# A change to a kernel

A Trainium2 kernel in Tile. Each change is traced through the code before it is run; then its result is given, and at the end why.

## The inputs

From the reference program:

~~~python
D_MODEL = 1024
BATCH = 1
SEQ = 1024
DEPTH = 1
N_META = 16
CHUNK = 128
RET_HEADS = 4
RET_DK = 128
RET_DV = 128
DSA_HEADS = 8
DSA_DH = 64
IDX_HEADS = 8
IDX_DH = 64
TOPK_MAX = 256
D_FF = 4 * D_MODEL
N_BUCKETS = 32
MAX_DISTANCE = 128
ROPE_BASE = 10000.0
EPS = 1e-6
NEG = -1e30
RET_W = RET_HEADS * RET_DV
DSA_W = DSA_HEADS * DSA_DH
D_MIX = RET_W + DSA_W
COL_SIZES = (RET_HEADS * RET_DK, RET_HEADS * RET_DK, RET_W, RET_W,
             DSA_W, DSA_DH, DSA_DH, IDX_HEADS * IDX_DH, IDX_DH, IDX_HEADS)
D_IN = sum(COL_SIZES)
SPLIT_POINTS = tuple(int(v) for v in np.cumsum(COL_SIZES)[:-1])
kernel_name = "hymba_retention_dsa_hybrid"
_drawn_inputs = setup_inputs
def setup_inputs(seed: int = 0) -> dict:
    key = jax.random.key(seed)
    ks = jax.random.split(key, 12)
    f32 = jnp.float32
    nrm = lambda k, s: jax.random.normal(k, s, dtype=f32)
    return {
        "x": nrm(ks[0], (BATCH, SEQ, D_MODEL)),
        "meta_tokens": nrm(ks[1], (N_META, D_MODEL)),
        "norm1_w": 1.0 + 0.02 * nrm(ks[2], (DEPTH, D_MODEL)),
        "w_in": nrm(ks[3], (DEPTH, D_MODEL, D_IN)) * D_MODEL ** -0.5,
        "ret_norm_w": 1.0 + 0.02 * nrm(ks[4], (DEPTH, RET_W)),
        "q_norm_w": 1.0 + 0.02 * nrm(ks[5], (DEPTH, DSA_DH)),
        "k_norm_w": 1.0 + 0.02 * nrm(ks[6], (DEPTH, DSA_DH)),
        "rel_bias": 0.5 * nrm(ks[7], (N_BUCKETS, DSA_HEADS)),
        "w_out": nrm(ks[8], (DEPTH, D_MIX, D_MODEL)) * D_MIX ** -0.5,
        "norm2_w": 1.0 + 0.02 * nrm(ks[9], (DEPTH, D_MODEL)),
        "w_ff1": nrm(ks[10], (DEPTH, D_MODEL, D_FF)) * D_MODEL ** -0.5,
        "w_ff2": nrm(ks[11], (DEPTH, D_FF, D_MODEL)) * D_FF ** -0.5,
    }
def setup_inputs(seed=0):
    import zlib
    import numpy as np
    out = dict(_drawn_inputs(seed))
    spreads = {}
    factors = {'norm1_w': 2.797, 'ret_norm_w': 6.895, 'q_norm_w': 8.0, 'k_norm_w': 8.0, 'norm2_w': 3.298}
    for name, (base, spread) in spreads.items():
        noise = np.random.default_rng([zlib.crc32(name.encode()), seed]).standard_normal(out[name].shape)
        drawn = base * np.exp(spread * noise) if base else spread * noise
        out[name] = __import__('jax').numpy.asarray(drawn.astype(out[name].dtype))
    for name, factor in factors.items():
        out[name] = (out[name] * factor).astype(out[name].dtype)
    return out
~~~

## The kernel

This version passes the check below. Parts that the changes do not touch are left out, as marked.

~~~python
from contextlib import ExitStack
import numpy as np
import concourse.bass as bass
import concourse.tile as tile
from concourse import mybir
from concourse._compat import with_exitstack
F32 = mybir.dt.float32
F32R = mybir.dt.float32r
BF = mybir.dt.bfloat16
I32 = mybir.dt.int32
AF = mybir.ActivationFunctionType
ALU = mybir.AluOpType
PSUM = bass.MemoryType.PSUM
DRAM = bass.MemoryType.DRAM
D = 1024
T = 1024
NM = 16
NB = 8
NK = NM + T
FF = 4096
NF = FF // 128
EPS = 1e-6
BIG = 1e30
TOPK = 256
# ... lines 25 to 30 stand in the diff
    inv = (np.float32(10000.0) ** (-np.arange(64, dtype=np.float32) / np.float32(64))).astype(np.float32)
    ang = (pos[:, None] * inv[None, :]).astype(np.float64)
    cos = np.zeros((128, 9, 64), np.float32)
    sin = np.zeros((128, 9, 64), np.float32)
    for b in range(9):
        a = ang[NM + 128 * b:NM + 128 * b + 128] if b < 8 else ang[:NM]
        cos[:len(a), b] = np.cos(a)
        sin[:len(a), b] = np.sin(a)
    lg = np.log(1.0 - 2.0 ** (-5.0 - np.arange(4)))
    i = np.arange(128)
    sc = 128.0 ** -0.5
    dec = np.zeros((128, 4, 128), np.float32)
    vec = np.zeros((128, 3, 4), np.float32)
    for h in range(4):
        dec[:, h] = np.exp(-lg[h] * 128.0) * (i[None, :] >= i[:, None])
        vec[:, 0, h] = np.exp(lg[h] * (i + 1.0))
        vec[:, 1, h] = np.exp(lg[h] * (127.0 - i)) * sc
        vec[:NM, 2, h] = np.exp(lg[h] * (15.0 - i[:NM])) * sc
    gam = [float(np.exp(lg[h] * 128)) for h in range(4)]
    L = WIN + 127
# ... lines 51 to 57 left out
    ident = np.eye(128, dtype=np.float32)
    pack = np.concatenate([a.reshape(128, -1) for a in (cos, sin, dec, vec)], axis=1)
    return ident, np.ascontiguousarray(pack), hot, gam
def chunks(n, c0=0):
    k = -(-n // 512)
    out = []
    for j in range(k):
        a, b = (n * j // k) // 2 * 2, (n * (j + 1) // k) // 2 * 2
        out.append((c0 + a, b - a))
    return out
@with_exitstack
def layer(ctx, tc, x, meta, norm1_w, w_in, ret_w, q_w, k_w, rel, w_out, norm2_w, w1, w2,
          ident_d, pack_d, hot_d, out, gam, dbg=None):
    nc = tc.nc
    dbg = dbg or (lambda name, ap: None)
    const = ctx.enter_context(tc.tile_pool(name="const", bufs=1))
    wp = ctx.enter_context(tc.tile_pool(name="wp", bufs=1))
    small = ctx.enter_context(tc.tile_pool(name="small", bufs=2))
# ... lines 76 to 81 left out
    big = stage.enter_context(tc.tile_pool(name="p1", bufs=1))
    pp = ctx.enter_context(tc.tile_pool(name="pp", bufs=2, space=PSUM))
    dr = ctx.enter_context(tc.tile_pool(name="dr", bufs=1, space=DRAM))
    def psA():
        return pp.tile([128, 512], F32, tag="A", name="psA", bufs=3)
    def psB():
        return pp.tile([128, 512], F32, tag="R", name="psB", bufs=5)
    psC = psD = psB
    p2 = {}
    def page(shape, dt, name):
        return pg.tile(shape, dt, tag="pg", name=name, bufs=8)
    def page_b(shape, dt, name):
        return p2["p"].tile(shape, dt, tag="pgb", name=name, bufs=4)
    def u_page(name):
        return page([128, 4, 512], F32R, name)
    nrows = [3]
    def row(name, shape=(128, D)):
        return big.tile(list(shape), F32, tag="row", name=name, bufs=nrows[0])
    def bcast(src, n):
        return bass.AP(tensor=src.tensor, offset=src.offset, ap=[[0, 128], [1, n]])
    ident = const.tile([128, 128], F32, name="ident")
    nc.sync.dma_start(ident, ident_d)
    nrow = const.tile([128, D], F32, name="nrow", tag="nrow")
    nc.sync.dma_start(nrow, bcast(norm1_w, D))
# ... lines 106 to 111 left out
    def rsqrt(ms, k, f=1.0, P=128):
        y = small.tile([128, k], F32, name="rs_y", tag=f"rsy{k}", bufs=6)
        nc.gpsimd.tensor_tensor(y[:P], ms, epst[f][:P, :k], op=ALU.add)
        nc.gpsimd.tensor_tensor(y[:P], y[:P], nhalf[:P, :k], op=ALU.pow)
        return y
    def norm_T(src, P, dst, u=None):
        ss = small.tile([128, 1], F32, name="ss")
        if u is None:
            u = row("u")
        nc.scalar.activation(u[:P, :D], src, AF.Square, scale=D ** -0.5, accum_out=ss[:P])
        r = rsqrt(ss[:P], 1, 1.0, P)
        nc.vector.scalar_tensor_tensor(u[:P, :D], src, r[:P], nrow[:P], op0=ALU.mult, op1=ALU.mult)
        for dg in range(2):
            tp = psB().rearrange("p (a b) -> p a b", a=4)
            for a in range(4):
                d = 4 * dg + a
                nc.tensor.transpose(tp[:, a, :P], u[:P, 128 * d:128 * d + 128], ident[:P, :P])
            hi, lo = dst(dg)
            nc.scalar.activation(hi, tp[:, :, :P], AF.Copy)
            nc.vector.tensor_tensor(lo, tp[:, :, :P], hi.bitcast(F32), op=ALU.subtract)
# ... lines 132 to 134 left out
    for b in (1, 2):
        xin[b] = px.tile([128, D], F32, tag="iq", name="xt", bufs=2)
    uth, utl = [], []
    for t in range(2):
        uth.append([u_page(f"uh{t}{g}") for g in range(2)])
        utl.append([u_page(f"ul{t}{g}") for g in range(2)])
    jk = big.tile([128, 128], BF, name="jk")
    jk_top = big.tile([128, NK], BF, name="jk_top")
    jk_cnt = big.tile([128, NM + 640], BF, name="jk_cnt")
    umh = const.tile([128, 8, NM], F32R, name="umh")
    uml = const.tile([128, 8, NM], F32R, name="uml")
    def load_x(b):
        xt = xin.get(b)
        if xt is None:
            xt = row("xt")
        nc.sync.dma_start(xt[:, :D], x[128 * b:128 * b + 128, :])
# ... lines 151 to 158 stand in the diff
        if alt:
            altc[0] += 1
        (nc.vector if alt and altc[0] % 2 else nc.gpsimd).tensor_tensor(shl, raw, shp.bitcast(F32), op=ALU.subtract)
        return hi, lo
    def load_cols(src, slices, d0=0, nd=8, alt=False):
        n = sum(w for _, w in slices)
        hs, ls = [], []
        for d in range(d0, d0 + nd, 2):
            raw = wp.tile([128, 2, n], F32, tag="wr", name="wr", bufs=3)
            w = slices[0][1]
            step = slices[1][0] - slices[0][0] if len(slices) > 1 else 0
            if len(slices) > 2:
                for j in range(2):
                    a = bass.AP(tensor=src.tensor, offset=src[128 * (d + j):, slices[0][0]:].offset,
                                ap=[[src.shape[1], 128], [step, len(slices)], [1, w]])
                    nc.sync.dma_start(raw[:, j].rearrange("p (s w) -> p s w", w=w), a)
            else:
                c = 0
                for s, w in slices:
                    nc.sync.dma_start(raw[:, :, c:c + w],
                                      src[128 * d:128 * d + 256, s:s + w].rearrange("(j p) w -> p j w", p=128))
                    c += w
            for j in range(2):
                h, l = split(raw[:, j], n, alt)
                hs.append(h)
                ls.append(l)
# ... lines 185 to 190 left out
    def proj(ps, b, hs, ls, c0, n):
        P = NM if b == 8 else 128
        for d in range(8):
            uh, ul = u_sl(b, d)
            wh, wl = hs[d][:, c0:c0 + n], ls[d][:, c0:c0 + n]
            nc.tensor.matmul(ps[:P, :n], uh, wh, start=d == 0, stop=False)
            nc.tensor.matmul(ps[:P, :n], ul, wh, start=False, stop=False)
            nc.tensor.matmul(ps[:P, :n], uh, wl, start=False, stop=d == 7)
    def do_norm1(b):
        if b == 8:
            xm = row("xt")
            nc.sync.dma_start(xm[:NM, :D], meta)
            norm_T(xm[:NM, :D], NM, lambda g: (umh[:, 4 * g:4 * g + 4, :], uml[:, 4 * g:4 * g + 4, :]))
        else:
            o = 128 * (b % 4)
            xt = load_x(b)
            norm_T(xt[:, :D], 128, lambda g: (uth[b // 4][g][:, :, o:o + 128], utl[b // 4][g][:, :, o:o + 128]))
    NS = 200
    kn = kp_.tile([128, 9, 64], F32, name="kn")
    vv = kp_.tile([128, 9, 128], F32R, name="vv")
    absw = const.tile([128, NB, 8], F32, name="absw")
    sgnw = const.tile([128, NB, 8], F32, name="sgnw")
    w8 = const.tile([128, NB, 8], F32, name="w8")
    kss = const.tile([128, 9], F32, name="kss")
    nc.vector.memset(kss, 1.0)
    def small_proj(b, hs, ls):
        P = NM if b == 8 else 128
        ps = psA()
        proj(ps, b, hs, ls, 0, NS)
        s = big.tile([128, NS], F32, name="smp", tag="smp", bufs=3)
        nc.scalar.activation(s[:P], ps[:P, :NS], AF.Copy)
        jk64 = jk[:, :64]
        nc.scalar.activation(jk64[:P], s[:P, 72:136], AF.Square, scale=0.125, accum_out=kss[:P, b:b + 1])
        nc.vector.tensor_copy(kn[:P, b], s[:P, 72:136])
        nc.scalar.activation(vv[:P, b, 0:64], s[:P, 136:200], AF.Copy)
        nc.vector.tensor_tensor(vv[:P, b, 64:128], s[:P, 136:200], vv[:P, b, 0:64].bitcast(F32), op=ALU.subtract)
        if b < 8:
            nc.vector.tensor_scalar(w8[:, b], s[:, 64:72], 8.0 ** -0.5, None, op0=ALU.mult)
            nc.vector.scalar_tensor_tensor(absw[:, b], w8[:, b], -1.0, w8[:, b], op0=ALU.mult, op1=ALU.max)
            nc.scalar.activation(sgnw[:, b], w8[:, b], AF.Sign)
        return s
    def stacks(tp, n, k0, hi, lo, sign):
        k = slice(k0, k0 + n)
        for a in (slice(0, 64), slice(64, 128)):
            nc.scalar.activation(hi[a, k], tp[0:64, :n], AF.Copy, scale=sign)
        for a in (slice(0, 64), slice(64, 128)):
            nc.vector.scalar_tensor_tensor(lo[a, k], tp[0:64, :n], sign, hi[0:64, k].bitcast(F32),
                                           op0=ALU.mult, op1=ALU.subtract)
    def key_T(srcs, k0, hi, lo, sign=1.0):
        tp = psB()
        n = 0
        for s, P in srcs:
            nc.tensor.transpose(tp[0:64, n:n + P], s, ident[:P, :P])
            n += P
        stacks(tp, n, k0, hi, lo, sign)
    ncol = [NM + 128 * (i + 1) for i in range(NB)]
    sc = [None] * NB
    def sc_tile(i, shape, dt, name):
        return kp_.tile(shape, dt, tag=f"sc{i}", name=name)
    def load_small():
        sh, sl = [], []
        lo8 = big.tile([128, 8, NS], F32R, tag="pk", name="wsl")
        for g in range(4):
            raw = wp.tile([128, 2, NS], F32, tag="wr", name="wrs", bufs=3)
            for c, w0, w in ((0, IK, 72), (72, DK, 128)):
                nc.sync.dma_start(raw[:, :, c:c + w], w_in[256 * g:256 * g + 256, w0:w0 + w].rearrange("(j p) w -> p j w", p=128))
            for j in range(2):
                hi = big.tile([128, NS], F32R, tag=("t1", "t2", "ro", "qkT")[g], name="wsh", bufs=2)
                lo = lo8[:, 2 * g + j]
                nc.scalar.activation(hi, raw[:, j], AF.Copy)
                (nc.vector if j else nc.gpsimd).tensor_tensor(lo, raw[:, j], hi.bitcast(F32), op=ALU.subtract)
                sh.append(hi)
                sl.append(lo)
        return sh, sl
    def index_q(b):
        ps = psA()
        proj(ps, b, ih, il, 0, 512)
        nat = wp.tile([128, 512], F32, tag="rl", name="nat", bufs=2)
        nc.scalar.activation(nat, ps, AF.Copy, scale=0.125)
        tp = psB()
        for c in range(4):
            nc.tensor.transpose(tp[:, 128 * c:128 * c + 128], nat[:, 128 * c:128 * c + 128], ident)
# ... lines 273 to 280 left out
    def index(i, st):
        sc[i] = sc_tile(i, [128, ncol[i]], F32, "sc")
        for h in range(8):
            for c0, w in chunks(ncol[i]):
                dst = sc[i][:, c0:c0 + w]
                ps = psC()
                nc.tensor.matmul(ps[:, :w], st[:, h], ikh[:, c0:c0 + w], start=True, stop=False)
                nc.tensor.matmul(ps[:, :w], st[:, h], ikl[:, c0:c0 + w], start=False, stop=True)
                r = big.tile([128, 512], F32, tag="oh", name="rl", bufs=3)
                nc.scalar.activation(r[:, :w], ps[:, :w], AF.Relu, scale=absw[:, i, h:h + 1])
                if h == 0:
                    nc.vector.tensor_scalar(dst, r[:, :w], sgnw[:, i, h:h + 1], None, op0=ALU.mult)
                else:
                    nc.vector.scalar_tensor_tensor(dst, r[:, :w], sgnw[:, i, h:h + 1], dst, op0=ALU.mult, op1=ALU.add)
        diag = sc[i][:, ncol[i] - 128:]
        nc.gpsimd.affine_select(diag, diag, pattern=[[-1, 128]], compare_op=ALU.is_ge, fill=-BIG,
                                base=0, channel_multiplier=1)
    do_norm1(0)
    L = hot_d.shape[1]
    hot = wp.tile([32, L], F32, tag="rl", name="hot", bufs=2)
# ... lines 301 to 303 left out
    g1 = dr.tile([8, L], F32, name="g1")
    gd = dr.tile([128, 8, L], F32, name="gd")
    ps = psA()
    nc.tensor.matmul(ps[:8, :L], relt, hot, start=True, stop=True)
    gt = wp.tile([8, L], F32, tag="rl", name="gt", bufs=2)
# ... lines 309 to 350 left out
    for b in range(9):
        P = NM if b == 8 else 128
# ... lines 353 to 361 left out
    def rotate(ps, P, b, nqk, name):
        src = ps[:P, 0:128 * nqk].rearrange("p (q s c) -> p q s c", q=nqk, s=2)
# ... lines 364 to 374 left out
        ps = psA()
# ... lines 376 to 384 left out
    def ret_in(h, c):
        hs, ls = st["w", h]
        q = c % 4
        if q == 0:
            st["ss", h] = small.tile([128, 4], F32, name="ssr")
            st["oh", h] = big.tile([128, 4, 128], F32, name="oh", tag="oh", bufs=3)
            st["fg", h] = big.tile([128, 4, 128], F32, name="fg", tag="fg", bufs=2)
        ps = psA()
# ... lines 393 to 402 left out
    def ret_out(h, c, ro, vz, ssr, oh, fg):
        q = c % 4
        S = st["S", h]
        tp = psB()
# ... lines 407 to 416 left out
        p2 = psD()
# ... lines 418 to 424 left out
        nc.scalar.activation(jk, oh[:, q], AF.Square, scale=2.0 * 128.0 ** -0.5, accum_out=ssr[:, q:q + 1])
        if q == 3:
            r = rsqrt(ssr, 4, 4.0)
            for j in range(4):
                nc.vector.scalar_tensor_tensor(oh[:, j], oh[:, j], r[:, j:j + 1], fg[:, j], op0=ALU.mult, op1=ALU.mult)
            nc.sync.dma_start(yrd[:, c - 3:c + 1, 128 * h:128 * h + 128], oh)
            dbg(f"yr{h}{c // 4}", oh.rearrange("p a b -> p (a b)"))
    hs, ls = load_cols(w_in, [(DQ, 512)], alt=True)
    for b in range(NB):
        ps = psA()
        proj(ps, b, hs, ls, 0, 512)
        p3 = ps.rearrange("p (h c) -> p h c", h=8)
        sq = wp.tile([128, 8, 64], F32, tag="rl", name="sq", bufs=2)
        nc.scalar.activation(sq, p3, AF.Square)
        ssq = small.tile([128, 8], F32, name="ssq")
        nc.vector.tensor_reduce(ssq, sq, axis=mybir.AxisListType.X, op=ALU.add)
        r = rsqrt(ssq, 8, 64.0)
        qn = wp.tile([128, 8, 64], F32, tag="rl", name="qn", bufs=2)
        nc.vector.tensor_tensor(qn, p3, r[:, :, None].to_broadcast([128, 8, 64]), op=ALU.mult)
        nc.gpsimd.tensor_tensor(qn, qn, qgain[:, None, :].to_broadcast([128, 8, 64]), op=ALU.mult)
# ... lines 445 to 447 left out
    wins = {i: min(ncol[i], WIN) for i in range(NB)}
    for i in range(NB):
        n = ncol[i]
        win = wins[i]
        segs[i] = [(c0, w, False) for c0, w in chunks(n - win)] + [(n - win, win, True)]
    qst = {}
    at = {}
    kc = [0]
    def open_att():
        at["q"] = page([128, 2, 8, 128], F32R, "qs")
        at["m"] = page([128, 2, 4, WIN], F32, "mb")
    def load_q(i):
        qr = wp.tile([128, 512], F32, tag="rl", name="qr", bufs=2)
        nc.sync.dma_start(qr, qd[:, i])
        tp = psA()
        for c in range(4):
            nc.tensor.transpose(tp[:, 128 * c:128 * c + 128], qr[:, 128 * c:128 * c + 128], ident)
        qst[i] = at["q"][:, i % 2]
        t4 = tp.rearrange("p (c n) -> p c n", c=4)
        q4 = qst[i].rearrange("p (c e) n -> p c e n", e=2)
        for e in range(2):
            a, z = (slice(0, 64), slice(64, 128)) if e == 0 else (slice(64, 128), slice(0, 64))
            nc.scalar.activation(q4[a, :, e], t4[a], AF.Copy)
            nc.vector.tensor_tensor(q4[z, :, e], t4[a], q4[a, :, e].bitcast(F32), op=ALU.subtract)
    def attend_p(i, g):
        n = ncol[i]
        win = wins[i]
        mb = at["m"][:, g]
        u = 2 * i + g
        nc.gpsimd.tensor_tensor(mb[:, :, :win], bias[:, 4 * g:4 * g + 4, WIN - win:],
                                sc[i][:, None, n - win:].to_broadcast([128, 4, win]), op=ALU.add)
        P = []
        sums = small.tile([128, 4], F32, name="sums")
        rs = small.tile([128, 4], F32, name="rs")
        for hh in range(4):
            per = 4 if i < 3 else 2
            if hh % per == 0:
                pp2 = (page if u < 4 or u % 4 >= 2 and i >= 3 else page_b)([128, per, NK if i >= 3 else n], F32, "P")
            p = pp2[:, hh % per]
            mn = small.tile([128, len(segs[i])], F32, name="mn", tag=f"mn{len(segs[i])}")
            for k, (c0, w, last) in enumerate(segs[i]):
                ps = psA()
                nc.tensor.matmul(ps[:, :w], qst[i][:, 4 * g + hh, :], knh[:, c0:c0 + w], start=True, stop=False)
                nc.tensor.matmul(ps[:, :w], qst[i][:, 4 * g + hh, :], knl[:, c0:c0 + w], start=False, stop=True)
                nc.vector.tensor_tensor_reduce(
                    out=p[:, c0:c0 + w], in0=ps[:, :w], in1=mb[:, hh, :win] if last else sc[i][:, c0:c0 + w],
                    scale=1.0, scalar=3e38, op0=ALU.add, op1=ALU.min, accum_out=mn[:, k:k + 1])
            m1 = mn
            if len(segs[i]) > 1:
                m1 = small.tile([128, 1], F32, name="m1")
                nc.vector.tensor_reduce(m1, mn, axis=mybir.AxisListType.X, op=ALU.min)
            nc.scalar.activation(p[:, :n], p[:, :n], AF.Exp, scale=-1.0, bias=m1, accum_out=sums[:, hh:hh + 1])
            P.append(p)
            yield
# ... lines 502 to 504 left out
    def attend_v(i, g):
        P, rs = res.pop((i, g))
        if g == 0:
            ydsa[i] = p2["p"].tile([128, 4, 128], F32, tag="yd", name="yd", bufs=4) if i else ap_.tile([128, 4, 128], F32, name="yd0")
        y = ydsa[i]
        pv = psD()
        tiles = [(8, 0, NM)] + [(b, NM + 128 * b, 128) for b in range(i + 1)]
        for k, (b, k0, kp) in enumerate(tiles):
            tp = psB()
            for hh in range(4):
                nc.tensor.transpose(tp[:kp, 128 * hh:128 * hh + 128], P[hh][:, k0:k0 + kp], ident)
            if "h" not in at:
                at["h"] = [page([128, 4, 512], F32R, "ph")]
            kc[0] += 1
            e = kc[0] % 2
            ph, pl = at["h"][e // 2][:, e % 2], at["h"][e // 2][:, 2 + e % 2]
            nc.scalar.activation(ph[:kp], tp[:kp], AF.Copy)
            nc.vector.tensor_tensor(pl[:kp], tp[:kp], ph[:kp].bitcast(F32), op=ALU.subtract)
            nc.tensor.matmul(pv, vv[:kp, b, :], ph[:kp], start=k == 0, stop=False)
            nc.tensor.matmul(pv, vv[:kp, b, :], pl[:kp], start=False, stop=k == len(tiles) - 1)
            yield
        rb = psB()
        for hh in range(4):
            nc.tensor.transpose(rb[:, 128 * hh:128 * hh + 128], rs[:, hh:hh + 1].to_broadcast([128, 128]), ident)
        r4 = rb.rearrange("p (c e n) -> p c e n", c=2, e=2)
        p4 = pv.rearrange("p (c e n) -> p c e n", c=2, e=2)
        tmp = small.tile([128, 2, 128], F32, name="ytmp", tag="ytmp", bufs=1)
        for e in range(2):
            a, z = (slice(0, 64), slice(64, 128)) if e == 0 else (slice(64, 128), slice(0, 64))
            nc.scalar.activation(tmp[a], p4[z, :, e], AF.Copy)
            nc.vector.tensor_tensor(tmp[a], p4[a, :, e], tmp[a], op=ALU.add)
            nc.vector.tensor_tensor(y[a, 2 * g:2 * g + 2], r4[a, :, e], tmp[a], op=ALU.mult)
        if g == 1:
            dbg(f"yd{i}", y.rearrange("p a b -> p (a b)"))
    nrow = const.tile([128, D], F32, name="nrow2", tag="nrow")
# ... lines 540 to 568 stand in the diff
    def out_mm(ch, b, ys, hp):
# ... lines 570 to 599 stand in the diff
            e = min(live, key=lambda v: v[0])
            try:
                next(e[2])
                e[0] += 1.0 / e[1]
            except StopIteration:
                live.remove(e)
    prev = None
    for h in range(4):
        st["w", h] = load_cols(w_in, [(o + 128 * h, 128) for o in (RQ, RK, RV, RG)])
        ret_meta(h)
        for c in range(NB):
            if h == 3 and c == 5:
                open_att()
                load_q(0)
            if h == 3 and c == 6:
                load_q(1)
            if h == 3 and c == 7:
                spread((4, attend_p(0, 0)))
# ... lines 618 to 622 left out
    spread((4, attend_p(0, 1)))
    def count_ge(g, cand, cnt, jk_):
        for j, i in enumerate(g):
            nc.vector.tensor_scalar(jk_[:, :ncol[i]], sc[i], cand[:, j:j + 1], 0.0, op0=ALU.is_ge, op1=ALU.add,
                                    accum_out=cnt[:, j:j + 1])
    def count_sign(g, cand, cnt):
        for j, i in enumerate(g):
            nc.scalar.activation(jk_top[:, :ncol[i]], sc[i], AF.Sign, scale=-1.0, bias=cand[:, j:j + 1],
                                 accum_out=cnt[:, j:j + 1])
    def topk(g, on_act):
        k = len(g)
        def st(name, dt, bufs=2):
            return small.tile([128, k], dt, name=name, tag=f"{name}{g[0]}", bufs=bufs)
# ... lines 636 to 641 left out
        nc.vector.tensor_scalar(t0, cnt, TOPK - 0.5, -1.0, op0=ALU.is_ge, op1=ALU.add)
        step = st("tstep", I32, 1)
        if on_act:
            nc.vector.tensor_scalar(step, t0, 2.0, 1.0, op0=ALU.mult, op1=ALU.add)
        cand = st("tcand", I32)
        nc.vector.tensor_scalar(cand, t0, 1 << 30, None, op0=ALU.bitwise_xor)
        for bit in range(30, -1, -1):
            cnt = st("tcnt", F32)
            tt = st("tt", I32)
            if on_act:
                count_sign(g, cand.bitcast(F32), cnt)
                for j, i in enumerate(g):
                    nc.vector.tensor_scalar(tt[:, j:j + 1], cnt[:, j:j + 1], ncol[i] - 2.0 * TOPK + 1.5, float(1 << bit),
                                            op0=ALU.is_gt, op1=ALU.mult)
            else:
                count_ge(g, cand.bitcast(F32), cnt, jk_)
                nc.vector.tensor_scalar(tt, cnt, TOPK - 0.5, float(1 << bit), op0=ALU.is_lt, op1=ALU.mult)
            yield
# ... lines 660 to 665 left out
        if on_act:
            up1 = st("tcand", I32)
            nc.gpsimd.tensor_tensor(up1, cand, step, op=ALU.add)
# ... lines 669 to 671 left out
            nc.vector.scalar_tensor_tensor(tt, cnt, TOPK - 0.5, step, op0=ALU.is_ge, op1=ALU.mult)
            fin = st("tfin", I32, 1)
            nc.gpsimd.tensor_tensor(fin, cand, tt, op=ALU.add)
            cand = fin
        thr = cand.bitcast(F32)
        for j, i in enumerate(g):
            n = ncol[i]
            Tj = thr[:, j:j + 1]
            need = small.tile([128, 1], F32, name="need")
            nc.vector.tensor_scalar(jk_[:, :n], sc[i], Tj, 0.0, op0=ALU.is_gt, op1=ALU.add, accum_out=need)
            nc.vector.tensor_scalar(need, need, -1.0, float(TOPK), op0=ALU.mult, op1=ALU.add)
            eq = big.tile([128, NK], BF, tag="eq", name="eq", bufs=1)
            nc.vector.tensor_scalar(eq[:, :n], sc[i], Tj, None, op0=ALU.is_equal)
            cum = row("cum", (128, NK))
            nc.vector.tensor_tensor_scan(cum[:, :n], eq[:, :n], eq[:, :n], 0.0, op0=ALU.add, op1=ALU.max)
            nc.vector.scalar_tensor_tensor(eq[:, :n], cum[:, :n], need, eq[:, :n], op0=ALU.is_le, op1=ALU.mult)
            nc.vector.scalar_tensor_tensor(eq[:, :n], sc[i], Tj, eq[:, :n], op0=ALU.is_gt, op1=ALU.add)
            nc.vector.tensor_scalar(sc[i], eq[:, :n], -BIG, BIG, op0=ALU.mult, op1=ALU.add)
            diag = sc[i][:, n - 128:]
            nc.gpsimd.affine_select(diag, diag, pattern=[[-1, 128]], compare_op=ALU.is_ge, fill=BIG,
# ... lines 692 to 697 left out
            except StopIteration:
                runs.remove(g)
    dbg("mk7", sc[7])
    dbg("mk1", sc[1])
    stage.close()
    p2["p"] = ctx.enter_context(tc.tile_pool(name="p2", bufs=1))
    pieces = {4: [(0, 0)], 5: [(0, 1)], 7: [(0, 2)], 9: [(0, 3)], 10: [(1, 0)], 11: [(1, 1)], 12: [(1, 2)],
              13: [(1, 3)], 14: [(1, 4)], 15: [(1, 5)]}
    for u in range(2, 2 * NB):
        i, g = u // 2, u % 2
        if g == 0 and i + 1 < NB:
            load_q(i + 1)
        work = [(4, attend_p(i, g))]
        if u == 2:
            work.append((2, attend_v(0, 0)))
        work.append(((u - 1) // 2 + 2, attend_v((u - 1) // 2, (u - 1) % 2)))
# ... lines 714 to 796 stand in the diff
        if k == 1:
# ... lines 798 to 822 stand in the diff
    arrays, args = {}, []
    def add(name, a):
        arrays[name] = a
        args.append(nc.dram_tensor(name, a.shape, mybir.dt.from_np(a.dtype), kind="ExternalInput").ap())
    for name in _INS:
        a = np.ascontiguousarray(inputs[name])
        if name in ("x", "w_in", "w_out", "w_ff1", "w_ff2"):
            a = a[0]
        add(f"in_{name}_dram", a)
    ident, pack, hot, gam = shape_constants()
    add("ident_dram", ident)
    add("pack_dram", pack)
    add("hot_dram", hot)
    args.append(nc.dram_tensor("out_0_dram", (T, D), F32, kind="ExternalOutput").ap())
    with tile.TileContext(nc, schedule_with_timeline_sim=True) as tc:
        layer(tc, *args, gam, dbg=dbg(nc, tc) if dbg else None)
    return arrays
def kernel(**inputs):
# ... lines 841 to 845 left out
    return r.results[0]["out_0_dram"].reshape(1, T, D)
~~~

## The check

Each version is built for the chip and then run in the instruction-level simulator with its race detector on. The run must end, and the outputs must be finite and agree with the reference within bounds. A version can fail by a data race, a semaphore race, a deadlock, NaN or inf, wrong values, a read of memory that it has not written, or a refusal by the build. The simulator fills memory that was never written with NaN and refuses most reads of bytes that still belong to an earlier tile. Tile gives a tile its slot at its first write; tiles of one tag take their slots in the order in which the code first writes them, while other ready work may be reordered; a deadlock over slots is found when the kernel is built.

## Change 1, to the kernel above

~~~diff
--- before.py
+++ after.py
@@ -25,6 +25,7 @@
 RQ, RK, RV, RG, DQ, DK, DV, IQ, IK, IW = 0, 512, 1024, 1536, 2048, 2560, 2624, 2688, 3200, 3264
 WIN = 240
 WB = 9
+E1S, E1L, E2AS, E2AL, E2BS, E2BL = "p", "pv", "v", "v", "p", "vvp"
 SCRATCH = 1024
 def shape_constants():
     pos = np.arange(NK, dtype=np.float32)
@@ -151,8 +152,7 @@
         return xt
     altc = [0]
     def split(raw, n, alt=False):
-        hi = wp.tile([128, n], F32R, tag="wh", name="wh", bufs=WB)
-        lo = wp.tile([128, n], F32R, tag="wl", name="wl", bufs=WB)
+        hi, lo = [wp.tile([128, n], F32R, tag=f"w{k}", name=f"w{k}", bufs=WB) for k in "hl"]
         shp = hi if len(raw.shape) == 2 else hi.rearrange("p (a b) -> p a b", a=raw.shape[1])
         shl = lo if len(raw.shape) == 2 else lo.rearrange("p (a b) -> p a b", a=raw.shape[1])
         nc.scalar.activation(shp, raw, AF.Copy)
@@ -540,29 +540,26 @@
     nc.sync.dma_start(nrow, bcast(norm2_w, D))
     hd = dr.tile([128, NB, D], F32, name="hd")
     ow = {}
-    acc = {}
-    def acc_sl(b, ch):
-        if (b, ch) in acc:
-            return acc[b][:, 512 * ch:512 * ch + 512]
-        return None
+    hrow = []
     oc = [0]
     def out_prep(ch, b):
         yr = wp.tile([128, 512], F32, tag="rl", name="yr", bufs=2)
         nc.sync.dma_start(yr, yrd[:, b])
-        hp = acc_sl(b, ch)
-        if hp is None:
-            hp = p2["p"].tile([128, 512], F32, tag="hp", name="hp", bufs=2)
+        if "y" not in at:
+            at["y"] = [[p2["p"].tile([128, 512], F32R, tag="aop", name="ys", bufs=6) for _ in range(4)],
+                       page([128, 4, 512], F32R, "ys")]
+            at["y"][1] = [at["y"][1][:, k] for k in range(4)]
+            at["hp"] = [p2["p"].tile([128, 512], F32, tag="aop", name="hp", bufs=6) for _ in range(2)]
+        oc[0] += 1
+        hp = at["hp"][oc[0] % 2]
         nc.sync.dma_start(hp, x[128 * b:128 * b + 128, 512 * ch:512 * ch + 512])
         tp = psB()
         for c in range(4):
             nc.tensor.transpose(tp[:, 128 * c:128 * c + 128], yr[:, 128 * c:128 * c + 128], ident)
-        if "y" not in at:
-            at["y"] = [p2["p"].tile([128, 4, 512], F32R, name="ys"), page([128, 4, 512], F32R, "ys")]
-        oc[0] += 1
-        ys = at["y"][oc[0] % 2].rearrange("p k (c n) -> p k c n", c=4)
+        ys = [a.rearrange("p (c n) -> p c n", c=4) for a in at["y"][oc[0] % 2]]
         for k, src in enumerate((tp.rearrange("p (c n) -> p c n", c=4), ydsa[b])):
-            nc.scalar.activation(ys[:, k], src, AF.Copy)
-            (nc.gpsimd if k else nc.vector).tensor_tensor(ys[:, 2 + k], src, ys[:, k].bitcast(F32), op=ALU.subtract)
+            nc.scalar.activation(ys[k], src, AF.Copy)
+            (nc.gpsimd if k else nc.vector).tensor_tensor(ys[2 + k], src, ys[k].bitcast(F32), op=ALU.subtract)
         return ys, hp
     def out_w(ch, alt=False):
         ow[0] = load_cols(w_out, [(512 * ch, 512)], alt=alt)
@@ -570,30 +567,20 @@
         hs, ls = ow[0]
         ps = psB()
         for d in range(8):
-            yh, yl = ys[:, d // 4, d % 4], ys[:, 2 + d // 4, d % 4]
+            yh, yl = ys[d // 4][:, d % 4], ys[2 + d // 4][:, d % 4]
             nc.tensor.matmul(ps, yh, hs[d], start=d == 0, stop=False)
             nc.tensor.matmul(ps, yl, hs[d], start=False, stop=False)
             nc.tensor.matmul(ps, yh, ls[d], start=False, stop=d == 7)
             yield
-        nc.vector.tensor_tensor(hp, ps, hp, op=ALU.add)
-        if acc_sl(b, ch) is None:
-            nc.sync.dma_start(hd[:, b, 512 * ch:512 * ch + 512], hp)
+        dst = hrow[0][:, b % 2, :512] if b >= 4 and ch == 0 else hp
+        nc.vector.tensor_tensor(dst, ps, hp, op=ALU.add)
+        nc.sync.dma_start(hd[:, b, 512 * ch:512 * ch + 512], dst)
     def out_piece(ch, b):
         if b == 0:
             out_w(ch, ch == 0)
         pre = out_prep(ch, b)
         yield
         yield from out_mm(ch, b, *pre)
-    def norm2_a(b):
-        if "n" not in at:
-            at["n"] = [page([128, 2, D], F32, "nr") for _ in range(2)]
-        nr = at["n"][b % 2]
-        nc.sync.dma_start(nr[:, 0], hd[:, b])
-        norm2(b, nr[:, 0], nr[:, 1])
-    def norm2(b, src, u=None):
-        s = slice(128 * (b % 4), 128 * (b % 4) + 128)
-        norm_T(src, 128, lambda g: (u2h[b // 4][g][:, :, s], u2l[b // 4][g][:, :, s]), u)
-    units = [(i, g) for i in range(NB) for g in range(2)]
     def spread(*gens):
         live = [[0.5 / n, n, g] for n, g in gens]
         while live:
@@ -714,83 +701,70 @@
         for ch, b in pieces.get(u, ()):
             work.append((9, out_piece(ch, b)))
         spread(*work)
+    G = 2
+    NP = NF // G
+    ADD, SUB = ALU.add, ALU.subtract
+    U = {m: [page_b([128, 4, 512], F32R, f"u{m}{k}") for k in "hl"] for m in (2, 4)}
+    f1 = [page([128, 4, 4, 128], F32, "f1") for _ in range(2)]
+    def norm2(b, src, u):
+        ss = small.tile([128, 1], F32, name="ss")
+        nc.scalar.activation(u, src, AF.Square, scale=D ** -0.5, accum_out=ss)
+        r = rsqrt(ss, 1)
+        nc.vector.scalar_tensor_tensor(u, src, r, nrow, op0=ALU.mult, op1=ALU.mult)
+        s = slice(128 * (b % 4), 128 * (b % 4) + 128)
+        tps = []
+        for dg in range(2):
+            tp = psB().rearrange("p (a b) -> p a b", a=4)
+            for a in range(4):
+                d = 4 * dg + a
+                nc.tensor.transpose(tp[:, a], u[:, 128 * d:128 * d + 128], ident)
+            tps.append(tp)
+        def halves(m, x, eng):
+            h, l = [v[:, :, s] for v in U[m]]
+            nc.scalar.activation(h, x, AF.Copy)
+            eng.tensor_tensor(l, x, h.bitcast(F32), op=SUB)
+        def temp(tag="rl"):
+            if tag == "rl":
+                return wp.tile([128, 4, 128], F32, tag="rl", name="ut", bufs=2)
+            return p2["p"].tile([128, 4, 128], F32, tag="yd", name="ut", bufs=4)
+        def total(m, x, y, op, eng):
+            t = temp()
+            nc.vector.tensor_tensor(t, x, y, op=op)
+            halves(m, t, eng)
+        g1, g2 = f1[0][:, b % 4], f1[1][:, b % 4]
+        if b < 4:
+            nc.scalar.activation(g1, tps[0], AF.Copy)
+            halves(2, tps[0], nc.vector)
+            nc.scalar.activation(g2, tps[1], AF.Copy)
+            total(4, tps[1], g1, SUB, nc.gpsimd)
+        else:
+            t = temp("yd")
+            nc.scalar.activation(t, tps[0], AF.Copy)
+            total(3, t, tps[1], SUB, nc.gpsimd)
+            halves(5, tps[1], nc.vector)
+            total(6, tps[0], g1, ADD, nc.gpsimd)
+            total(7, tps[1], g2, ADD, nc.vector)
     def norms_a():
+        nr = [page([128, 2, D], F32, "nr") for _ in range(2)]
         for b in range(4):
-            norm2_a(b)
+            nc.sync.dma_start(nr[b % 2][:, 0], hd[:, b])
+            norm2(b, nr[b % 2][:, 0], nr[b % 2][:, 1])
             yield
-    u2h = [[page_b([128, 4, 512], F32R, f"vh0{g}") for g in range(2)], None]
-    u2l = [[page_b([128, 4, 512], F32R, f"vl0{g}") for g in range(2)], None]
     spread((NB + 1, attend_v(NB - 1, 1)), (9, out_piece(1, 6)), (5, norms_a()))
     att.close()
     keep.close()
-    G = 2
     big = ctx.enter_context(tc.tile_pool(name="p3", bufs=1, side="right"))
-    nrows[0] = 2
-    for b in (4, 5, 6, 7, 0, 1, 2, 3):
-        if b % 2 == 0:
-            pair = page([128, 2, D], F32, "acc")
-        acc[b] = pair[:, b % 2]
-    for b in (4, 5, 6):
-        nc.sync.dma_start(acc[b][:, 512:], hd[:, b, 512:])
-    for b in range(4, 8):
-        acc[b, 0] = True
-    acc[7, 1] = True
-    u2h[1] = [u_page(f"vh1{g}") for g in range(2)]
-    u2l[1] = [u_page(f"vl1{g}") for g in range(2)]
-    hbuf = {k: [big.tile([128, T], F32R, name=f"{k}{j}") for j in range(4)] for k in ("hh", "hl")}
-    def ff1_w(g, alt=False):
-        hl = {}
-        for dg in range(2):
-            raw = wp.tile([128, 4, 128 * G], F32, tag="wr", name="wr1", bufs=3)
-            nc.sync.dma_start(raw, w1[512 * dg:512 * dg + 512, 128 * G * g:128 * G * (g + 1)].rearrange("(a p) f -> p a f", p=128))
-            for f in range(G):
-                hl[f, dg] = split(raw[:, :, 128 * f:128 * f + 128], 512, alt)
-        return hl
-    def ff1_t(g, hl, t):
-        for f in range(G):
-            n = (G * g + f) % 4
-            hh, hl_ = hbuf["hh"][n], hbuf["hl"][n]
-            ps = psA()
-            for d in range(8):
-                wh, wl = hl[f, d // 4]
-                a = slice(128 * (d % 4), 128 * (d % 4) + 128)
-                rh, rl = u2h[t][d // 4][:, d % 4, :], u2l[t][d // 4][:, d % 4, :]
-                nc.tensor.matmul(ps, wh[:, a], rh, start=d == 0, stop=False)
-                nc.tensor.matmul(ps, wl[:, a], rh, start=False, stop=False)
-                nc.tensor.matmul(ps, wh[:, a], rl, start=False, stop=d == 7)
-                yield
-            s = slice(512 * t, 512 * t + 512)
-            r = wp.tile([128, 512], F32, tag="rl", name="rf", bufs=2)
-            nc.scalar.activation(r, ps, AF.Relu)
-            nc.vector.scalar_tensor_tensor(r, ps, 0.0, r, op0=ALU.max, op1=ALU.mult)
-            nc.scalar.activation(hh[:, s], r, AF.Copy)
-            nc.gpsimd.tensor_tensor(hl_[:, s], r, hh[:, s].bitcast(F32), op=ALU.subtract)
-    def ff1(g):
-        hl = ff1_w(g)
-        for t in range(2):
-            spread((16, ff1_t(g, hl, t)))
-        return [(hbuf["hh"][(G * g + f) % 4], hbuf["hl"][(G * g + f) % 4]) for f in range(G)]
-    def ff2(g, hid):
-        ws = []
-        for f in range(G):
-            raw = wp.tile([128, D], F32, tag="wr", name="wr2", bufs=3)
-            r0 = 128 * (G * g + f)
-            nc.sync.dma_start(raw, w2[r0:r0 + 128, :])
-            ws.append([split(raw[:, 512 * ch:512 * ch + 512], 512) for ch in range(2)])
-        for b in range(NB):
-            s = slice(128 * b, 128 * b + 128)
-            for ch in range(2):
-                ps = psC() if ch else psD()
-                for f in range(G):
-                    hh, hl_ = hid[f]
-                    wh, wl = ws[f][ch]
-                    nc.tensor.matmul(ps, hh[:, s], wh, start=f == 0, stop=False)
-                    nc.tensor.matmul(ps, hl_[:, s], wh, start=False, stop=False)
-                    nc.tensor.matmul(ps, hh[:, s], wl, start=False, stop=f == G - 1)
-                dst = acc[b][:, 512 * ch:512 * ch + 512]
-                nc.vector.tensor_tensor(dst, ps, dst, op=ALU.add)
-            if g == NF // G - 1:
-                nc.sync.dma_start(out[s, :], acc[b])
+    def page_c(shape, dt, name):
+        return big.tile(shape, dt, tag="pgc", name=name, bufs=5)
+    hrow.append(page_c([128, 2, D], F32, "hrow"))
+    def load_h(b):
+        nc.sync.dma_start(hrow[0][:, b % 2, 512:], hd[:, b, 512:])
+    for m, pg_ in ((5, page), (3, page), (6, page_c), (7, page_c)):
+        U[m] = [pg_([128, 4, 512], F32R, f"u{m}{k}") for k in "hl"]
+    def norm2_b(b):
+        norm2(b, hrow[0][:, b % 2], wp.tile([128, D], F32, tag="wr", name="un", bufs=3))
+        if b < 6:
+            load_h(b + 2)
     todo = [(1, 7), (0, 4), (0, 5), (0, 6), (0, 7)]
     pre = out_prep(*todo[0])
     for k, (ch, b) in enumerate(todo):
@@ -798,25 +772,199 @@
             out_w(0, True)
         nxt = out_prep(*todo[k + 1]) if k < 4 else None
         spread((8, out_mm(ch, b, *pre)))
+        if k == 0:
+            load_h(4)
+            load_h(5)
         pre = nxt
-        if k == 2:
-            norm2(4, acc[4])
-    def norms():
-        for b in range(5, 8):
-            norm2(b, acc[b])
-            yield
-    w0 = ff1_w(0, True)
-    spread((16, ff1_t(0, w0, 0)), (3, norms()))
+        if k >= 2:
+            norm2_b(k + 2)
+    W1 = {2: ("b1", "b2", ADD), 4: ("b2",), 3: ("a1",), 5: ("a1", "a2", ADD), 6: ("b1", "a1", SUB), 7: ("a2", "b2", SUB),
+          1: ("a1", "b2", ADD)}
+    EVAC = {2: [("1b", 1), ("2b", -1)], 4: [("1b", "+"), ("1a", 1)], 3: [("2a", 1), ("2b", "+")], 5: [("2a", "+"), ("1a", "-")],
+            6: [("2b", "+")], 7: [("1a", "+")], 1: [("1a", "+"), ("2b", "+")]}
+    FIN = {("1b", 4), ("2a", 5), ("1a", 1), ("2b", 1)}
+    ORD = (2, 4, 3, 5, 6, 7, 1)
+    groups = [(1, ORD[:2]), (0, ORD), (1, ORD[2:])] + [(p, ORD) for p in range(2, NP)]
+    units = [(gi, p, m) for gi, (p, ms) in enumerate(groups) for m in ms]
+    hid = {q: dr.tile([128, NP, 512], F32, name=f"hid{q}") for q in ("1a", "1b", "2a", "2b")}
+    raws = {}
+    def w1_load(gi, dg):
+        if gi >= len(groups):
+            return
+        p = groups[gi][0]
+        raw = wp.tile([128, 4, 128 * G], F32, tag="wr", name="wr1", bufs=3)
+        nc.sync.dma_start(raw, w1[512 * dg:512 * dg + 512, 128 * G * p:128 * G * (p + 1)].rearrange("(a p) f -> p a f", p=128))
+        raws[gi, dg] = raw
+    ec = [0]
+    def eng(pattern):
+        ec[0] += 1
+        return nc.gpsimd if pattern[ec[0] % len(pattern)] == "p" else nc.vector
+    def operand(srcs, op, e1, e2):
+        hi, lo = [wp.tile([128, 512], F32R, tag=f"w{k}", name=f"w{k}", bufs=WB) for k in "hl"]
+        s = srcs[0]
+        view = (lambda v: v) if len(s.shape) == 2 else (lambda v: v.rearrange("p (a b) -> p a b", a=s.shape[1]))
+        if len(srcs) == 2:
+            s = view(wp.tile([128, 512], F32, tag="rl", name="sum", bufs=2))
+            e1.tensor_tensor(s, *srcs, op=op)
+        nc.scalar.activation(view(hi), s, AF.Copy)
+        e2.tensor_tensor(view(lo), s, view(hi).bitcast(F32), op=SUB)
+        return hi, lo
+    wops = {}
+    def prep1(n):
+        if n >= len(units):
+            return
+        gi, p, m = units[n]
+        if n == 0:
+            w1_load(0, 0)
+            w1_load(0, 1)
+        if n == 0 or units[n - 1][0] != gi:
+            w1_load(gi + 1, 0)
+        spec = W1[m]
+        srcs = [raws[gi, int(k[1]) - 1][:, :, 128 * "ab".index(k[0]):128 * "ab".index(k[0]) + 128] for k in spec[:2]]
+        wops[n] = operand(srcs, spec[2] if len(spec) > 2 else None, eng(E1S), eng(E1L))
+        if n + 1 == len(units) or units[n + 1][0] != gi:
+            w1_load(gi + 1, 1)
+    C = {}
+    AHEAD1 = 4
+    def unit1(n):
+        gi, p, m = units[n]
+        prep1(n + AHEAD1)
+        hi, lo = wops.pop(n)
+        ps = psA() if n % 2 else psB()
+        uh, ul = U[m]
+        for d in range(4):
+            a = slice(128 * d, 128 * d + 128)
+            nc.tensor.matmul(ps, hi[:, a], uh[:, d], start=d == 0, stop=False)
+            nc.tensor.matmul(ps, lo[:, a], uh[:, d], start=False, stop=False)
+            nc.tensor.matmul(ps, hi[:, a], ul[:, d], start=False, stop=d == 3)
+        for q, how in EVAC[m]:
+            if how in (1, -1):
+                tag, k = ("yd", 4) if q in ("1a", "2b") else ("aop", 6)
+                C[p, q] = p2["p"].tile([128, 512], F32, tag=tag, name="c" + q, bufs=k)
+                nc.scalar.activation(C[p, q], ps, AF.Copy, scale=float(how))
+            else:
+                c = C[p, q]
+                nc.vector.tensor_tensor(c, c, ps, op=ADD if how == "+" else SUB)
+                if (q, m) in FIN:
+                    nc.scalar.activation(c, c, AF.Relu)
+                    nc.scalar.activation(c, c, AF.Square)
+                    nc.sync.dma_start(hid[q][:, p], C.pop((p, q)))
+    NO = 4
+    NQ = NP // NO
+    grp = {}
+    def load_g(o, q):
+        if o >= NQ:
+            return
+        pg_ = {"1a": page, "a2": page, "a1": page_b, "2a": page_b}.get(q, page_c)
+        t = pg_([128, NO, 512], F32, "g" + q)
+        if q in hid:
+            nc.sync.dma_start(t, hid[q][:, NO * o:NO * o + NO])
+        else:
+            c0 = 512 * (int(q[1]) - 1)
+            r0 = 128 * G * NO * o
+            nc.sync.dma_start(t, w2[r0:r0 + 128 * G * NO, c0:c0 + 512]
+                              .rearrange("(j i p) n -> i p j n", i=G, p=128)["ab".index(q[0])])
+        grp[o, q] = t
+    STAGES = [(3, ("1a",), ("a2", "b2", SUB)),
+              (6, ("2a", "1a", SUB), ("a1", "a2", ADD)),
+              (5, ("1a", "1b", ADD), ("b2",)),
+              (7, ("1b", "2b", SUB), ("b1", "b2", ADD)),
+              (1, ("1a", "2b", ADD), ("a1", "b2", ADD)),
+              (4, ("2b",), ("b1", "a1", SUB)),
+              (2, ("2a", "2b", ADD), ("a1",))]
+    NS_ = len(STAGES)
+    AFTER = {1: ("a2", "a1", "2a"), 3: ("1b",), 4: ("b2", "1a"), 5: ("b1",), 6: ("2b",)}
+    fops = {}
+    AHEAD2 = 3
+    def prep2(n):
+        if n >= NQ * NS_ * NO or n in fops:
+            return
+        o, s, j = n // (NS_ * NO), n // NO % NS_, n % NO
+        m, a, b = STAGES[s]
+        def get(spec, es, el):
+            return operand([grp[o, k][:, j] for k in spec[:2]], spec[2] if len(spec) > 2 else None, eng(es), eng(el))
+        fops[n] = get(a, E2AS, E2AL), get(b, E2BS, E2BL)
+        if j == NO - 1:
+            for q in AFTER.get(s, ()):
+                load_g(o + 1, q)
+    M = {}
+    def combine(k, j, op):
+        for tb in range(4):
+            eng("pv").tensor_tensor(M[k][:, tb], M[k][:, tb], M[j][:, tb], op=op)
+    def store(k, t, n, tb):
+        r0 = 512 * (t - 1) + 128 * tb
+        nc.sync.dma_start(out[r0:r0 + 128, 512 * (n - 1):512 * n], M[k][:, tb])
+    COMBOS = {0: [(6, 2, SUB)], 1: [(6, 3, ADD)], 2: [(3, 5, ADD)], 3: [(7, 5, SUB)], 4: [(7, 1, ADD), (6, 1, ADD)],
+              5: [(7, 4, ADD), (2, 4, ADD)]}
+    def stage2(o, s):
+        m = STAGES[s][0]
+        n0 = (o * NS_ + s) * NO
+        last = o == NQ - 1 and s == NS_ - 1
+        ps = [psA() if s % 2 == 0 and tb < 3 else psB() for tb in range(4)]
+        steps = [(tb, j) for tb in range(4) for j in range(NO)] if last else [(tb, j) for j in range(NO) for tb in range(4)]
+        if last:
+            for j in range(NO):
+                prep2(n0 + j)
+        for tb, j in steps:
+            if tb == 0:
+                prep2(n0 + j + AHEAD2)
+            (ah, al), (bh, bl) = fops[n0 + j]
+            t = slice(128 * tb, 128 * tb + 128)
+            nc.tensor.matmul(ps[tb], ah[:, t], bh, start=j == 0, stop=False)
+            nc.tensor.matmul(ps[tb], al[:, t], bh, start=False, stop=False)
+            nc.tensor.matmul(ps[tb], ah[:, t], bl, start=False, stop=j == NO - 1)
+            if j == NO - 1:
+                dst = M[m][:, tb]
+                if last:
+                    nc.vector.tensor_tensor(M[6][:, tb], M[6][:, tb], ps[tb], op=SUB)
+                    store(6, 2, 2, tb)
+                if o == 0 and m in (1, 2, 3):
+                    nc.scalar.activation(dst, ps[tb], AF.Copy)
+                else:
+                    nc.vector.tensor_tensor(dst, ps[tb], dst, op=ADD)
+                if last:
+                    store(2, 2, 1, tb)
+        if o == NQ - 1:
+            for c in COMBOS.get(s, ()):
+                combine(*c)
+            if s in (2, 5):
+                for tb in range(4):
+                    store(*((3, 1, 2) if s == 2 else (7, 1, 1)), tb)
+    for n in range(2):
+        prep1(n)
+    norm2_b(7)
+    for n in range(2, AHEAD1):
+        prep1(n)
+    U[1] = [page([128, 4, 512], F32R, f"u1{k}") for k in "hl"]
+    for n in range(4):
+        unit1(n)
     for b in range(4):
-        nc.sync.dma_start(acc[b], hd[:, b])
-    for b in range(NB):
-        dbg(f"h{b}", acc[b])
-    spread((16, ff1_t(0, w0, 1)))
-    hid = [(hbuf["hh"][f], hbuf["hl"][f]) for f in range(G)]
-    for g in range(NF // G):
-        nxt = ff1(g + 1) if g + 1 < NF // G else None
-        ff2(g, hid)
-        hid = nxt
+        s = slice(128 * b, 128 * b + 128)
+        t = wp.tile([128, 4, 128], F32, tag="rl", name="ut", bufs=2)
+        nc.gpsimd.tensor_tensor(t, f1[0][:, b], U[5][0][:, :, s].bitcast(F32), op=ADD)
+        nc.gpsimd.tensor_tensor(t, t, U[5][1][:, :, s].bitcast(F32), op=ADD)
+        nc.scalar.activation(U[1][0][:, :, s], t, AF.Copy)
+        nc.gpsimd.tensor_tensor(U[1][1][:, :, s], t, U[1][0][:, :, s].bitcast(F32), op=SUB)
+    for n in range(4, len(units)):
+        unit1(n)
+        if n == len(units) - 30:
+            for q in ("1a", "a2", "b2"):
+                load_g(0, q)
+    for m in (3, 6, 5, 7, 1, 4):
+        M[m] = page([128, 4, 512], F32, f"m{m}")
+    for q in ("2a", "a1", "1b", "b1", "2b"):
+        load_g(0, q)
+    M[2] = page_c([128, 4, 512], F32, "m2")
+    for m, b, ch in ((6, 4, 1), (5, 0, 1), (7, 0, 0), (4, 4, 0)):
+        nc.sync.dma_start(M[m], hd[:, b:b + 4, 512 * ch:512 * ch + 512])
+    for n in range(AHEAD2):
+        prep2(n)
+    for tb in range(4):
+        nc.gpsimd.tensor_tensor(M[7][:, tb], M[7][:, tb], M[4][:, tb], op=SUB)
+        nc.gpsimd.tensor_tensor(M[7][:, tb], M[7][:, tb], M[5][:, tb], op=ADD)
+    for o in range(NQ):
+        for s in range(NS_):
+            stage2(o, s)
 _INS = ["x", "meta_tokens", "norm1_w", "w_in", "ret_norm_w", "q_norm_w", "k_norm_w", "rel_bias", "w_out",
         "norm2_w", "w_ff1", "w_ff2"]
 def build(nc, inputs, dbg=None):
~~~

### Trace

**1. The hunks, in order.**
- Constants `E1S`…`E2BL` hold engine patterns.
- `split` allocates the same `wh`/`wl` tags through a comprehension.
- `acc` goes away; `hrow`, `at["hp"]` and tag `aop` (6 × 2 KiB) arrive. `ys` becomes a list of [128,512] pieces.
- `out_mm` writes `hp` or `hrow[0][:, b % 2, :512]`, then stores to `hd`.
- `norm2_a` and the old `norm2` go; a new `norm2` fills `U[2..7]` and `f1`.
- The p3 pool holds tag `pgc` (5 × 8 KiB).
- FF1 and FF2 become seven-product block multiplies through DRAM tiles `hid`, with accumulators `M`.

**2. FF1 algebra.** Call u11, u21 the first and second d half of tokens 0–511, and u12, u22 those of tokens 512–1023.
- For b<4, `halves(2, tps[0])` gives u11 and `total(4, tps[1], g1, SUB)` gives u21−u11.
- For b≥4, the code gives U3 = u12−u22, U5 = u22, U6 = u12+u11 and U7 = u22+u21. U1 is later `f1[0]` + U5hi + U5lo = u11+u22.
- With A = [[a1,a2],[b1,b2]], `W1` gives the seven Strassen left factors for exactly those U.
- `EVAC` gives 1a = M4−M5+M7+M1, 1b = M2+M4, 2a = M3+M5 and 2b = −M2+M3+M6+M1, which are C11, C21, C12 and C22.
- `FIN` names the last contribution of each under `ORD` 2,4,3,5,6,7,1. Relu followed by Square matches the removed max(x,0)·relu(x).

**3. FF2 algebra and the residual.** Left blocks are [[1a,1b],[2a,2b]], right blocks [[a1,a2],[b1,b2]]; every `STAGES` row is the matching product.
- Loaded seeds: M6=h22, M5=h12, M7=h11, M4=h21. M7 then becomes h11−h21+h12.
- In the last o, `(7,5,SUB)` removes h12 and `(7,4,ADD)` restores h21, so M7 ends as h11+C11.
- M3+=M5 carries h12. At s=1 `(6,3,ADD)` runs before s=2 changes M3, so M6 gets the pure product.
- Does M6 lose part of −M2? `(6,2,SUB)` takes M2 through o=2, and the last stage subtracts `ps[tb]`. M2 gains M4 only at s=5, after that subtraction. The store targets agree, so the sum is complete.

**4. Weight rows.** `hid[q][:, p]` covers hidden rows 256p + 128i. `load_g` views w2 as `(j i p) n` from r0 = 1024·o, with i chosen by a/b, so j corresponds to p = 4o+j. For o=3 this ends at row 4096.

**5. hrow.** At k=0, `load_h(4)` and `load_h(5)` fill the right halves after out (1,7) was emitted. `out_mm(0,4)` at k=1 and (0,5) at k=2 fill the left ones.
- `norm2_b(4)` at k=2 reads a complete row, then `load_h(6)` reuses half 0; (0,6) comes at k=3, after that read.
- (0,7) at k=4 follows `norm2_b(5)`. `norm2_b(7)` runs after `prep1(1)`, with both halves written.
- No half is read before its writer, and the tile accesses give Tile the WAR edges.

**6. `aop` and out_prep.** Four `ys`, two `hp`: six slots. Two sets alternate on `oc`, and `out_prep` is at most one ahead of `out_mm`. Later `C` tiles 1b/2a need a slot only after emitted `out_mm` readers. `yd` has 4 slots: ydsa[4..7] are held late, but the `temp("yd")` in `norm2_b(4)` follows the emitted `out_prep(0,4)`, the last reader of ydsa[4]. In stage 1 the split group makes C[1,1a], C[1,2b], C[0,1a] and C[0,2b] live together, exactly four; p=0 ends before p=2 begins.

**7. `pg`, eight slots.** At the loop end, q and m are finished and (7,0)'s two P pages are free: four slots, matching `nr`×2 and `f1`×2. Then U3 and U5 need four: two P pages of (7,1), `h`, and two nr are available. U1 needs two: the remaining one and the ys page. Total f1+U5+U3+U1 = 8.
- 1a and a2 then take the f1 slots. At n=82 the units are at p=11, and f1's last reader, the U1 loop, was emitted much earlier.
- Five M pages (M6, M5, M7, M4 and M3) take U3/U5/U1 slots after the last unit. `load_g(1,"a2")` precedes M1's first write at s=4; seven slots are then held, plus one free, and old a2 releases after emitted s=1 preps. This does not cycle.

**8. `pgc` and `pgb`.** hrow, U6, U7 make five. b2 takes hrow's slot; 1b, b1, 2b and M2 take the others. M2's first write at s=6 comes after `load_g(1,…)` of all four pgc names. Each load follows the last reader of its old tile: 1b s=3, b2 s=4, b1 s=5, 2b s=6. So M2 finds a slot.
- Is `a1` reloaded too early in `AFTER[1]`, since s=4,5,6 still read it? The key is `(o + 1, q)`, so old a1 survives, and pgb has four slots for a1, 2a and their successors, so the early loads find a slot.

**9. `wr`, three slots.** `prep1(0)` loads (0,0), (0,1), (1,0). `prep1(1)` is last in its group; its `w1_load(1,1)` follows `operand`, and (0,0)'s only reader was `prep1(0)`. `un` in `norm2_b(7)` takes the next freed slot. `prep1(2)` then loads (2,0), the third live one. At prep1(8), (2,1) comes after group 1's readers. The cycle continues.

**10. `wh`/`wl`, nine slots.** Stage 1 holds at most five pairs. Stage 2 holds n to n+3, two pairs each, eight. In the final stage four preps hold eight; `n in fops` stops repeats. `rl` sums are consumed within each `operand`.

**11. PSUM.** Even stages use three A and one R, odd ones four R; R peaks at five. s=6 to s=0 waits on emitted evacuations only. In the `norms_a` spread, pv and the `out_mm` bank stay open, leaving three R for `norm2`'s two. Every accumulation owns a whole bank, consistent with the Trainium skill on PSUM: a first matmul clears bits over its whole bank.

**12. Engine legality.** The Trainium skill's PSUM page bars GpSimd from PSUM and allows VectorE one PSUM tensor input. `total` does its PSUM arithmetic on `nc.vector`; the gpsimd calls read `t`, an SBUF tile. `halves(2, tps[0], nc.vector)` and `halves(5, …, nc.vector)` stay on VectorE. `operand` and `combine` only see SBUF. The U tiles and operands are written as F32R, as the matmuls need.

**13. Space.** p2: formerly pgb 32 + yd 8 + hp 4 + ys 8 = 52 KiB; now 32+8+12 = 52. p3: formerly two rows 8 + hbuf 32 = 40; now 5×8 = 40. `wr1` and `un` are 4 KiB, as `wr` was. No growth in those pools.

**14. Weighing.** No fault was found. The riskiest new access is the early `load_g(o + 1, "a1")`, closed by the separate key and `page_b`'s `bufs=4`. The remaining risk lies in slot order and rounding of the recombined products; three-term F32R splits are kept throughout. The forecast is a pass.

Verdict before the run: it passes the check (chance of passing: 84 in 100).

### Result

The version passed the check.

## Why change 1 passed

A near version deadlocked:

~~~text
DeadlockException: Deadlock detected!
Tile gb2_9962 (needed by I-9963, InstDMACopy from kernel.py::865) is waiting for a slot of tag 'pgc' of pool 'p3' (bufs=5); all of that tag's slots are held by hrow_7617, u6h_7622, u6l_7623, u7h_7624, u7l_7625.
Tile un_7998 (needed by I-8000, InstActivation from kernel.py::711) is waiting for a slot of tag 'wr' of pool 'wp' (bufs=3); all of that tag's slots are held by wr1_7972, wr1_7984, wr1_7986.
If the tiles on a line above must be live at the same time, raise bufs= for their tag or give some of them another tag.
  line 990, in kernel: arrays = build(nc, inputs)
  line 983, in build: with tile.TileContext(nc, schedule_with_timeline_sim=True) as tc:
~~~

From that version to this one:

~~~diff
--- before.py
+++ after.py
@@ -931,7 +931,9 @@
                 for tb in range(4):
                     store(*((3, 1, 2) if s == 2 else (7, 1, 1)), tb)
-    for n in range(AHEAD1):
+    for n in range(2):
         prep1(n)
     norm2_b(7)
+    for n in range(2, AHEAD1):
+        prep1(n)
     U[1] = [page([128, 4, 512], F32R, f"u1{k}") for k in "hl"]
     for n in range(4):
~~~

The place most likely to break was tag `wr` (`bufs=3`), shared by `wr1` and the scratch `un` of `norm2_b(7)`.

Here `un` follows only two preps. First writes run (0,0), (0,1), (1,0), (1,1), `un`, (2,0). (1,1) reuses (0,0) after `prep1(0)`; `un` reuses (0,1), last read by `prep1(1)`; (2,0), loaded in `prep1(2)`, can take `un`'s slot after its transposes.

The near version ran four preps first, so (2,0) preceded `un`. The three holders were then likely (1,0), (1,1) and (2,0), matching the message's `wr1_7972, wr1_7984, wr1_7986`. Group 1 is units 2 to 8, and unit 8 reads both (1,0) and (1,1). That prep needs a `sum` from `rl`, coded after `norm2_b(7)`'s `rl` tiles, which need `un`. The cycle closes.

The `pgc` line likely follows: `hrow` cannot be released before `norm2_b(7)` reads it, so `gb2` waits.

That tiles of one tag are first written in code order is the rule that the check states; the printed lines and the message supply the case. A build-time deadlock yields no program.

On a chip. No chip run of this version is shown, and a pass in the simulator leaves that open.

The trace in hindsight. Step 9 decided it: it has `un` take "the next freed slot" before `prep1(2)` loads (2,0). It neither named that slot, (0,1), nor asked about the other order, and step 14 put the main risk at `load_g(o + 1, "a1")` instead.

Step 3: "after that subtraction" follows the mention of the last stage. `(2,4,ADD)` at s=5 comes after `(6,2,SUB)` at s=0 but before the s=6 subtraction; the sums still hold.

Step 13: "pgb 32" is 32.5 KiB, since P tiles of 2·1040·4 = 8320 bytes size its four slots. Both p2 totals are 52.5, so no growth stands.

The build settles slot order; the pass settles rounding for the simulator only.

To carry over. When scratch shares a small slot tag with prefetched loads, list the tag's first writes in code order and check that each slot it needs is released by work that does not itself depend on the scratch, including through other tags such as `rl`.
